# A change to a kernel

A Trainium2 kernel in raw Bass. Each change is traced through the code before it is run; then its result is given, and at the end why.

## The inputs

From the reference program:

~~~python
D_MODEL = 1024
BATCH = 1
SEQ = 1024
DEPTH = 2
N_MIXERS = 2
GRID_W = 64
N_MEM = 256
MEM_HEADS = 4
MEM_DH = 64
MEM_W = MEM_HEADS * MEM_DH
NA_HEADS = 12
NA_DH = 64
NA_W = NA_HEADS * NA_DH
WIN_H_MAX = 8
WIN_W = 16
ML_HEADS = 4
ML_DH = 192
ML_W = ML_HEADS * ML_DH
CONV_K = 5
CHUNK = 128
MIX_W = NA_W + MEM_W
N_EXPERTS = 16
N_GROUPS = 4
EXPERTS_PER_GROUP = N_EXPERTS // N_GROUPS
TOP_K = 2
D_EXPERT = 512
MOE_BLOCK = 128
ALPHA = (2 * DEPTH) ** 0.25
BETA = (8 * DEPTH) ** -0.25
LN_EPS = 1e-5
CHUNK_2 = 64
Q_BLOCK = 128
EPS = 1e-6
ROPE_THETA = 10000.0
RET_HEADS = 4
RET_HEAD_DIM = 64
RET_WIDTH = RET_HEADS * RET_HEAD_DIM
MLA_HEADS = 8
MLA_NOPE = 64
MLA_ROPE = 32
MLA_V = 64
MLA_WIDTH = MLA_HEADS * MLA_V
MLA_Q_RANK = 256
MLA_KV_RANK = 128
GLA_HEADS = 4
GLA_DK = 32
GLA_DV = 64
GLA_KWIDTH = GLA_HEADS * GLA_DK
GLA_WIDTH = GLA_HEADS * GLA_DV
GLA_GATE_RANK = 16
GLA_TAU = 16.0
MIX_WIDTH = RET_WIDTH + MLA_WIDTH + GLA_WIDTH
_drawn_inputs = setup_inputs
def setup_inputs(seed=0):
    out = dict(first_inputs(seed))
    for name, value in second_inputs(seed + 1).items():
        if name != "x":
            out[name + "_2"] = value
    return out
def setup_inputs(seed=0):
    import zlib
    import numpy as np
    out = dict(_drawn_inputs(seed))
    spreads = {}
    factors = {'mem_ln_g': 3.775,
     'mem_ln_b': 3.294,
     'na_rpb': 4.027,
     'ml_skip': 4.178,
     'norm_w_2': 6.975,
     'ada_b_2': 2.887,
     'mla_q_norm_2': 8.0,
     'w_uq_2': 2.735,
     'mla_kv_norm_2': 8.0,
     'gla_b_g2_2': 8.0,
     'gla_norm_2': 8.0,
     'final_norm_2': 2.885}
    for name, (base, spread) in spreads.items():
        noise = np.random.default_rng([zlib.crc32(name.encode()), seed]).standard_normal(out[name].shape)
        drawn = base * np.exp(spread * noise) if base else spread * noise
        out[name] = jnp.asarray(drawn.astype(out[name].dtype))
    for name, factor in factors.items():
        out[name] = (out[name] * factor).astype(out[name].dtype)
    return out
~~~

## The kernel

This version passes the check below. Parts that the changes do not touch are left out, as marked.

~~~python
from contextlib import contextmanager
import numpy as np
import concourse.bass as bass
from concourse import mybir
F32 = mybir.dt.float32
F32R = mybir.dt.float32r
I32 = mybir.dt.int32
U32 = mybir.dt.uint32
ALU = mybir.AluOpType
ACT = mybir.ActivationFunctionType
AX = mybir.AxisListType
P = 128
D = 1024
SEQ = 1024
TILES = SEQ // P
KT = D // P
BANK = 512
BANKS = 8
# ... lines 19 to 36 left out
KB = 1024
BASE = 16512
AT_X = 0
AT_XT = 32 * KB
AT_WORK = 64 * KB
# ... lines 42 to 44 left out
        self.io, self.mem = io, mem
# ... lines 46 to 55 left out
def stage(nc, *names, until_here=()):
    sems = [nc.alloc_semaphore(f"{n}_{nc.next_id()}") for n in names]
    with nc.Block() as block:
        yield block, dict(zip(names, sems))
    nc.clear_and_free_semaphores(sems + list(until_here))
    nc.all_engine_barrier()
# ... lines 62 to 64 left out
    def at(self, name, offset, shape, dtype=F32):
        self.n += 1
        size = int(np.prod(shape[1:])) * 4
        assert offset + size <= 207 * KB, (name, offset, size)
        return self.nc.alloc_sbuf_tensor_at(f"{name}_{self.n}", list(shape), dtype, offset=BASE + offset)
# ... lines 70 to 95 left out
    half = 32
# ... lines 97 to 111 left out
def copy_out(eng, dst, src, scale=None):
    if eng.engine == mybir.EngineType.Activation:
        return eng.activation(dst, src, ACT.Copy, scale=1.0 if scale is None else scale)
# ... lines 115 to 128 left out
def project(nc, core, chunks, slots, x, lows=None, highs=None, beside=None, front=None, ahead=0, modulation=None, prefetched=None):
# ... lines 130 to 138 left out
        loaded = [s["weights_loaded0"], s["weights_loaded1"]]
# ... lines 140 to 299 left out
        def _(act):
            if front:
                front.modulate(act, s)
            if split_x:
                for high, whole in zip(x.high, x.whole):
                    act.activation(high, whole, ACT.Copy).then_inc(s["x_high"], 1)
            if modulation:
                modulation.activate(act, s)
            empty(act, 1)
        if beside and beside.USES_POOL:
            @block.gpsimd
            def _(pool):
                beside.pool(pool, s)
# ... lines 313 to 315 left out
    core.const_table = core.mem.at("consts", AT_CONST, [P, CONST_COLS])
    core.const_end = AT_CONST + (CONST_COLS * 4 + 63) // 64 * 64
    at = 0
    core.c = {}
    for name, v in CONSTS.items():
        core.c[name] = core.const_table[:, at:at + v.shape[1]]
# ... lines 322 to 333 left out
        unit = 2.0 ** (e - bits + 1)
# ... lines 335 to 338 left out
    m, io = core.mem, core.io
    T = N_MEM // P
    W = AT_WORK
# ... lines 342 to 345 left out
    gain = m.at("mem_gain", W + 80 * KB, [P, KT])
    bias = m.at("mem_bias", W + 80 * KB + 64, [P, KT])
    stats = m.at("mem_stats", W + 81 * KB, [P, T, 2, 6])
    mv = m.at("mem_mv", W + 81 * KB + 128, [P, T, 2])
    rstd = m.at("mem_rstd", W + 81 * KB + 192, [P, T])
# ... lines 351 to 462 left out
            step = Steps(dve, s["steps"])
# ... lines 464 to 508 left out
        for half in range(SEQ // BANK):
# ... lines 510 to 521 left out
        self.core, self.first_job, self.last_job = core, 0, last_job
        m = core.mem
        self.turned = m.at("rpb_turned", AT_X + 20 * KB, [P, RPB_H, GRID_W])
# ... lines 525 to 566 left out
def neighbourhood(nc, core, qT, kT, v, v_odd, bias, mixT):
    m = core.mem
    units = [(r, pair) for pair in range(PAIRS) for rows in NA_GROUPS for r in rows]
    U = len(units)
    PER = 4
    KEYS = WIN_H * GRID_W
    NP = 4
# ... lines 574 to 627 left out
            def turn(u):
                pe.wait_ge(s["probs_ready"], u + 1)
                if u >= 2:
                    pe.wait_ge(s["turned_copied"], u - 1)
                for c in range(KEYS // P):
                    mm = pe.transpose(t_bank[u % 2][:, c * P:(c + 1) * P], probs[u % NP][:, c * P:(c + 1) * P], core.c["ident"])
                mm.then_inc(s["turned"], 1)
# ... lines 635 to 722 left out
def memory_attention(nc, core, qT, outT, base, weights, early):
    m = core.mem
    U = TILES
    NP = 3
    W = MEM_HEADS * N_MEM
# ... lines 728 to 739 left out
        def _(sp):
            for dst, view in weights.loads[0]:
                sp.dma_start(dst, view).then_inc(s["out_weights"], 16)
            sp.wait_ge(s["out_weights"], 16 * len(weights.loads[0]))
# ... lines 744 to 754 left out
            def turn(u):
                pe.wait_ge(s["exps_ready"], u + 1)
                for c in range(MEM_HEADS * CH):
                    if u >= 1 and c % 4 == 0:
                        pe.wait_ge(s["turned_copied"], 2 * (u - 1) + c // 4 + 1)
                    mm = pe.transpose(t_bank[c // 4][:, (c % 4) * P:(c % 4 + 1) * P], probs[:, u % NP, c * P:(c + 1) * P], core.c["ident"])
                    if c % 4 == 3:
                        mm.then_inc(s["turned"], 1)
# ... lines 763 to 826 left out
        def _(pool):
            for k in range(len(early.whole)):
                take_high(pool, early.high[k], early.whole[k]).then_inc(s["early_high"], 1)
                pool.wait_ge(s["early_high"], k + 1)
                leave_low(pool, early.low[k], early.whole[k], early.high[k]).then_inc(s["early_low"], 1)
# ... lines 832 to 846 left out
    scale = -(HEAD ** -0.5)
# ... lines 848 to 865 left out
    project(nc, core, chunks, slots, x, lows, highs, beside=BiasTable(core, before_last), ahead=2, modulation=core.modulations[0])
    bias = m.at("na_bias", AT_X, [P, 3, 2, RPB_H, GRID_W])
# ... lines 868 to 873 left out
    for half in range(2):
        raw = m.at("w_out", AT_WORK + (32 + 16 * half) * KB, [P, KT, BANK])
# ... lines 876 to 879 left out
    weights = OutWeights(loads, raws, lows, highs, False)
# ... lines 881 to 884 left out
def make_core(nc, io):
    core = Core(io, Memory(nc))
    core.psum = nc.alloc_psum_tensor("psum", [P, BANKS, BANK], F32)
    core.bank = [core.psum[:, i, :] for i in range(BANKS)]
    core.rpb_pad = nc.dram_tensor("rpb_pad", (NA_HEADS, RPB_H, 2 * GRID_W), F32, kind="Internal").ap()
    core.bias_rows = nc.dram_tensor("bias_rows", (PAIRS, P, RPB_H * GRID_W), F32, kind="Internal").ap()
    core.mod_gates = nc.dram_tensor("mod_gates", (DEPTH, D), F32, kind="Internal").ap()
    core.token_rows = nc.dram_tensor("token_rows", (SEQ, D), F32, kind="Internal").ap()
    core.expert_rows = nc.dram_tensor("expert_rows", (33 * P, D), F32, kind="Internal").ap()
    core.gate_rows = nc.dram_tensor("gate_rows", (P, 6, SEQ), F32, kind="Internal").ap()
    place_constants(core)
    core.mem_kT = core.mem.at("mem_kT", core.const_end, [P, 2, N_MEM])
    core.mem_v = core.mem.at("mem_v", core.const_end + 2 * KB, [P, N_MEM // P, MEM_W])
    core.const_end += 4 * KB
    core.router_w = core.mem.at("router_w", core.const_end + 9 * KB, [P, KT, 32])
    core.router_b = core.mem.at("router_b", core.const_end + 10 * KB, [P, N_EXPERTS])
    core.cos = core.mem.at("cos", core.const_end + 2 * KB, [P, TILES, 32])
    core.sin = core.mem.at("sin", core.const_end + 3 * KB, [P, TILES, 32])
    core.rstd = core.mem.at("rstd", core.const_end + 768, [P, TILES])
# ... lines 904 to 906 left out
TOP_K = 2
# ... lines 908 to 910 left out
class Modulation:
# ... lines 912 to 915 left out
    SUMS = 2
# ... lines 917 to 921 left out
        self.core, self.l, self.pace = core, l, pace
# ... lines 923 to 928 left out
        self.shift, self.scale = self.cols[:, 0:KT], self.cols[:, KT:2 * KT]
# ... lines 930 to 934 left out
        self.steps = 0
    def load(self, sp, s, c):
        io, l = self.core.io, self.l
# ... lines 938 to 960 left out
    def weigh(self, dve, s, n):
        if n == self.last + 4:
            self.finish(dve, s)
        for c in self.due.get(n, ()):
            self.weigh_chunk(dve, s, c)
# ... lines 966 to 995 left out
    def finish(self, dve, s):
        step = Steps(dve, s["mod_steps"])
        dve.wait_ge(s["ada_summed"], self.CHUNKS)
        dve.tensor_tensor(self.gate[:, :], self.gate_banks.rearrange("p b n -> p (b n)"), self.gate[:, :], ALU.add).then_inc(s["gate_ready"], 1)
        step.settle(dve.tensor_tensor(self.cols[:, :], self.col_bank, self.b_col[:, :], ALU.add))
        step.settle(dve.scalar_tensor_tensor(out=self.scale, in0=self.scale, scalar=1.0, in1=self.w_col[:, :], op0=ALU.add, op1=ALU.mult))
# ... lines 1002 to 1007 left out
    stats = m.at("ln_stats", top, [P, TILES, 2, 6])
    mv = m.at("ln_mv", top + 512, [P, TILES, 2])
    rstd = m.at("ln_rstd", top + 640, [P, TILES])
# ... lines 1011 to 1019 left out
        def _(sp):
            for t in range(TILES):
                sp.dma_start(x[:, t, :], source[t * P:(t + 1) * P, :]).then_inc(s[f"x_loaded{t}"], 16)
            for dst, view in weights.loads[1]:
                sp.dma_start(dst, view).then_inc(s["weights_loaded"], 16)
            sp.dma_start(g_rows[:, :], broadcast_rows(gain)).then_inc(s["vectors_loaded"], 16)
            sp.dma_start(b_rows[:, :], broadcast_rows(bias)).then_inc(s["vectors_loaded"], 16)
            for t in range(TILES):
                sp.wait_ge(s["rows_done"], t + 1)
                sp.dma_start(spill[t * P:(t + 1) * P, :], x[:, t, :]).then_inc(s["rows_stored"], 16)
            sp.wait_ge(s["rows_stored"], 16 * TILES)
# ... lines 1031 to 1066 left out
            summed = Steps(dve, s["summed"])
            measured = Steps(dve, s["measured"])
            inverted = Steps(dve, s["inverted"])
# ... lines 1070 to 1132 left out
    TILES = TILES // 2
# ... lines 1134 to 1136 left out
        self.gain, self.bias = core.io["ln_g"][layer, 1], core.io["ln_b"][layer, 1]
# ... lines 1138 to 1140 left out
        self.vectors_loaded = nc.alloc_semaphore(f"early_vectors_loaded_{layer}")
# ... lines 1142 to 1146 left out
class GatheredNorm:
    LAG = 2
# ... lines 1149 to 1151 left out
    def __init__(self, core, x, xT, picks, w, early, source, spill, following=None):
        m = core.mem
        top = core.const_end
        self.core, self.x, self.xT, self.picks, self.w, self.early = core, x, xT, picks, w, early
# ... lines 1156 to 1158 left out
        self.rstd = m.at("ln_rstd", top + 128, [P, TILES])
# ... lines 1160 to 1181 left out
        core, x, xT, diag, bufs, LAG = self.core, self.x, self.xT, self.diag, self.picks.bufs, self.LAG
        def turn(t):
            pe.wait_ge(s["rows_done"], t + 1)
            if t >= 2:
                pe.wait_ge(s["emptied"], t - 1)
            for k in range(KT):
                mm = pe.transpose(self.turn_banks(t)[:, k // 4, (k % 4) * P:(k % 4 + 1) * P], x[:, t, k * P:(k + 1) * P], core.c["ident"])
            mm.then_inc(s["turned"], 1)
# ... lines 1190 to 1205 left out
        core, x, xT, off, rstd, rms, LAG = self.core, self.x, self.xT, self.off, self.rstd, self.core.rstd, self.LAG
# ... lines 1207 to 1229 left out
        core, x, xT, w, LAG = self.core, self.x, self.xT, self.w, self.LAG
        total, off, rstd, junk, diag, rms, rms_junk = self.total, self.off, self.rstd, self.junk, self.diag, core.rstd, self.rms_junk
# ... lines 1232 to 1273 left out
def moe(nc, core, layer, x, xT, turned, following=None):
# ... lines 1275 to 1282 left out
    loaded = [[nc.alloc_semaphore(f"{part}_loaded{i}_{layer}") for part in ("gate", "up", "down")] for i in range(2)]
# ... lines 1284 to 1291 left out
        self.core, self.bufs, self.slots = core, bufs, slots
# ... lines 1293 to 1298 left out
def route(nc, core, x, xT, slots, wts, ids, bounds, parts, loaded):
# ... lines 1300 to 1329 left out
    raw = tmp([P, TOP_K, TILES])
# ... lines 1331 to 1342 left out
        def _(sp):
            load_expert(sp, parts, 0, loaded)
# ... lines 1345 to 1372 left out
        def _(act):
            act.activation(total[:, 0:1], core.c["ones"][:, 0:1], ACT.Sigmoid).then_inc(s["table_ready"], 1)
            for half in range(2):
                act.wait_ge(s["logits_ready"], half + 1)
                act.activation(partial[:, half * BANK:(half + 1) * BANK], b[3 + half][:, :], ACT.Copy).then_inc(s["logits_copied"], 1)
            act.wait_ge(s["logits_summed"], 1)
            act.activation(scores[:, :], b[0][:, 0:TE], ACT.Sigmoid).then_inc(s["scores_ready"], 1)
            act.wait_ge(s["ids_spread"], 1)
            act.activation(found[:, :], b[5][:, 0:P], ACT.Copy).then_inc(s["ids_copied"], 1)
        @block.vector
        def _(dve):
            step = Steps(dve, s["steps"])
# ... lines 1385 to 1417 left out
            step.settle(dve.tensor_tensor_scan(ends[:, :], core.c["ones"][:, 0:16], more[:, :], 0.0, ALU.add, ALU.add))
# ... lines 1419 to 1446 left out
def run_experts(nc, core, ids, bounds, parts, loaded, early, norm):
    m = core.mem
    W = parts[0]
# ... lines 1450 to 1460 left out
    PIECES = len(slices) // 3
# ... lines 1462 to 1492 left out
        def _(sp):
            for e in range(1, N_EXPERTS):
                if e == 1:
                    sp.wait_ge(s["rows_gathered"], 16)
                else:
                    sp.wait_ge(s["out_ready"], end_of(sp, e - 2) * 2 + 2)
                load_expert(sp, parts, e, loaded)
            sp.wait_ge(s["out_ready"], end_of(sp, N_EXPERTS - 2) * 2 + 2)
            early.load(sp)
            norm.sync(sp, s)
# ... lines 1503 to 1672 left out
ML_HEADS = 4
ML_DH = 192
ML_W = ML_HEADS * ML_DH
HF = ML_DH // 2
ML_TILES = ML_W // P
CONV_K = 5
DIRS = 2
STREAMS = DIRS * TILES * ML_HEADS
IEXP, CEXP, WEXP, FLOOR = range(4)
def stream(direction, chunk, head):
    return (direction * TILES + chunk) * ML_HEADS + head
def columns_of(vector):
    return vector.rearrange("(n p) -> p n", p=P)
# ... lines 1686 to 1708 left out
def ml_layer(nc, core, x, xT, rings, prefetched):
    m = core.mem
    W = AT_WORK
    slots, lows, highs = rings
    xmT = m.at("ml_xmT", W + 32 * KB, [P, ML_TILES, SEQ])
    xcT = m.at("ml_xcT", W + 64 * KB, [P, ML_TILES, SEQ])
# ... lines 1715 to 1727 left out
    jobs = [feature_jobs(0, 2, P, into(c)) for c in range(3)] + [feature_jobs(0, 2, P, keep_z(c)) for c in range(3)]
    jobs += [feature_jobs(0, 1, 16, keep_gates) + feature_jobs(16, 1, P, keep_qm(0)), feature_jobs(0, 1, P, keep_qm(1))]
    chunks = [(w[:, :, lo:hi], js) for (lo, hi), js in zip(ml_columns(core), jobs)]
    project(nc, core, chunks, slots, x_parts, lows, highs, beside=Conv(core, xmT, xcT, z_tiles), modulation=core.modulations[1], prefetched=prefetched)
    vals = m.at("ml_v", AT_XT, [P, TILES, ML_HEADS, ML_DH + 1])
    wq = HeadWeights(core)
# ... lines 1734 to 1740 stand in the diff
                 tiles_of(m.at("ml_xc_high", AT_XT, [P, ML_TILES, SEQ], F32R)) + tiles_of(m.at("ml_mem_high", W + 48 * KB, [P, 2, SEQ], F32R)))
    early = Halves(mix.whole[0:ML_TILES], mix.low[0:ML_TILES], mix.high[0:ML_TILES])
    loads, raws, lows, highs = [], [], [], []
    for half, at in enumerate((W, W + 96 * KB)):
        raw = m.at("ml_w_out", at, [P, KT, BANK])
        loads.append([(raw[:, :, :], rows_of(core.io["w_out"][1])[:, :, half * BANK:(half + 1) * BANK])])
        raws.append(tiles_of(raw))
# ... lines 1748 to 1750 left out
    weights = OutWeights(loads, raws, lows, highs, False)
    memory_attention(nc, core, qm, memT, W + 20 * KB, weights, early)
    return mix, weights
class Conv:
    USES_POOL, USES_TENSOR = False, False
# ... lines 1756 to 1759 left out
        self.core, self.xmT, self.xcT, self.z_tiles = core, xmT, xcT, z_tiles
        self.first_job = 18
        self.taps = core.mem.at("conv_w", core.const_end, [P, ML_TILES, CONV_K])
        self.bias = core.mem.at("conv_b", core.const_end + 256, [P, ML_TILES])
        self.added = 0
    def load(self, sp, s):
        io = self.core.io
        with sp.bass.allow_non_contiguous_dma(reason="a few weights a partition"):
# ... lines 1768 to 1790 left out
    def tile(self, dve, s, n):
        xmT, xcT, taps = self.xmT, self.xcT, self.taps
# ... lines 1793 to 1796 left out
        for j in others:
# ... lines 1798 to 1801 left out
            ins = dve.scalar_tensor_tensor(out=xcT[:, n, to], in0=xmT[:, n, of], scalar=taps[:, n, j:j + 1],
# ... lines 1803 to 1816 left out
def gates_and_values(nc, core, gatesT, wq, xmT, vals):
# ... lines 1818 to 1824 left out
    S = STREAMS
    H = S // 2
# ... lines 1827 to 1842 left out
    E = tile("exps", 4 * S)
# ... lines 1844 to 1852 left out
    with stage(nc, "weights_loaded", "weights_cleared", "values_ready", "values_copied", "loaded", "gates_turned", "steps", "exps", "abs_ready", "log_ready", "summands_ready", "sums_ready", "a_ready", "a_turned",
               "cummax_ready", "cummax_turned", "diag_ready", "peaks_ready", "exponents_ready", "exps_ready", "neg_ready", "neg_turned") as (block, s):
        @block.sync
        def _(sp):
            sp.dma_start(gb[:, :], broadcast_rows(core.io["ml_gate_b"][0].rearrange("g h -> (g h)"))).then_inc(s["loaded"], 16)
            wq.load(sp, s["weights_loaded"])
# ... lines 1859 to 1891 left out
        def _(act):
            act.wait_ge(s["abs_ready"], 1)
            act.activation(ab[:, :], ab[:, :], ACT.Exp, scale=-1.0).then_inc(s["exps"], 1)
            act.wait_ge(s["exps"], 1)
            act.activation(ab[:, :], ab[:, :], ACT.Ln, bias=c["ones"][:, 0:1]).then_inc(s["log_ready"], 1)
            for n, (h, t) in enumerate(pieces):
                act.wait_ge(s["values_ready"], n + 1)
                act.activation(vals[:, t, h, 0:ML_DH], bank[5 + n % v_banks][:, 0:ML_DH], ACT.Copy).then_inc(s["values_copied"], 1)
            act.wait_ge(s["exponents_ready"], 1)
            act.activation(E[:, :], E[:, :], ACT.Exp).then_inc(s["exps_ready"], 1)
        @block.vector
        def _(dve):
# ... lines 1904 to 1934 left out
            for n in range(TILES):
                for d in range(DIRS):
                    chunk = n if d == 0 else TILES - 1 - n
                    step.mark(dve.tensor_tensor(ul[:, col(d, chunk)], mc[:, col(d, chunk)], bank[3][:, col(d, chunk)], ALU.max))
                dve.wait_ge(s["steps"], step.n)
                if n < TILES - 1:
                    for d in range(DIRS):
                        chunk, after = (n, n + 1) if d == 0 else (TILES - 1 - n, TILES - 2 - n)
# ... lines 1943 to 1951 left out
            dve.tensor_tensor(E[:, FLOOR * S:(FLOOR + 1) * S], nu[:, :], b[:, :], ALU.subtract).then_inc(s["exponents_ready"], 1)
            dve.wait_ge(s["neg_turned"], 1)
            step.settle(dve.tensor_copy(nuT[:, :], bank[4][0:S, 0:P]))
        @block.gpsimd
        def _(pool):
            wq.clear(pool, s["weights_cleared"])
# ... lines 1958 to 1969 stand in the diff
        return self.order.index((kind, i))
    def two_earlier(self, kind, H, i):
        n = len(self.order) * H + self.at(kind, i) - 2
        if n < 0:
            return None
        H0, at = divmod(n, len(self.order))
        kind0, i0 = self.order[at]
        return kind0, self.count(kind0, H0, i0)
def heads(nc, core, xcT, wq, vals, table, hs):
    m = core.mem
    W = AT_WORK
    U = DIRS * TILES
    V = U - DIRS
    DV = ML_DH + 1
    qT = [m.at("ml_qT", W + at * KB, [HF, 2, SEQ]) for at in (32, 96)]
    kT = m.at("ml_kT", W + 40 * KB, [HF, 2, SEQ])
    keys = [m.at("ml_k", at, [P, TILES, ML_DH]) for at in (AT_XT + 25 * KB, W + 112 * KB)]
    decay = [m.at("r_decay", W + at * KB, [P, DIRS, TILES, P]) for at in (18, 104)]
    raw = m.at("r_raw", W + 26 * KB, [P, TILES, P])
    state = m.at("r_state", W + 48 * KB, [HF, DIRS, 2, 2, DV])
    kw = m.at("r_kw", W + 55 * KB, [P, 3, ML_DH])
# ... lines 1991 to 1996 stand in the diff
    items = HeadItems()
    def unit(h, u):
        n, d = divmod(u, DIRS)
        chunk = n if d == 0 else TILES - 1 - n
        return n, d, chunk, stream(d, chunk, h)
    def item_bank(kind, i):
        return bank[4 + items.at(kind, i) % 2]
# ... lines 2004 to 2012 stand in the diff
                earlier = items.two_earlier(kind, H, i)
                if earlier:
                    pe.wait_ge(emptied[earlier[0]], earlier[1])
                dst = item_bank(kind, i)
                if kind == "qk":
                    a, n, cols, _ = qk_of(H, i)
                    for j, f in pieces_of(H):
                        mm = pe.matmul(dst[0:HF, :], wq.of(a, H, j)[:, n * HF:(n + 1) * HF], xcT[:, f, cols], start=(j == 0), stop=(j == 1))
                    mm.then_inc(s["qk_ready"], 1)
                if kind == "keys":
# ... lines 2023 to 2026 left out
                    mm.then_inc(s["keys_ready"], 1)
# ... lines 2028 to 2031 left out
                                       start=True, stop=True)
                    mm.then_inc(s["spread_ready"], 1)
                if kind == "raw":
                    pe.wait_ge(s["qk_copied"], 8 * H + 8)
                    for chunk in range(4 * i, 4 * i + 4):
                        q = slice(chunk * P, (chunk + 1) * P)
# ... lines 2038 to 2043 stand in the diff
                for u in range(U):
                    n, d, chunk, j = unit(h, u)
                    q = slice(chunk * P, (chunk + 1) * P)
                    if u < DIRS:
                        pe.wait_ge(s["probs_ready"], DIRS * h + u + 1)
                    if U * h + u >= 2:
                        pe.wait_ge(s["num_ready"], U * h + u - 1)
                    pe.matmul(bank[u % 2][:, 0:DV], decay[h % 2][:, d, chunk, :], vals[:, chunk, h, :], start=True, stop=True).then_inc(s["intra_ready"], 1)
                    if u < V:
                        at = V * h + u
                        pe.wait_ge(s["kw_ready"], at + 1)
                        if at >= 2:
                            pe.wait_ge(s["state_ready"], at - 1)
# ... lines 2057 to 2059 left out
                        mm.then_inc(s["update_ready"], 1)
                    if u >= DIRS:
                        at = V * h + u - DIRS
                        pe.wait_ge(s["state_ready"], at + 1)
                        if at >= 2:
                            pe.wait_ge(s["carried_ready"], at - 1)
# ... lines 2066 to 2074 stand in the diff
                src = item_bank(kind, i)
                if kind == "qk":
                    a, n, cols, dst = qk_of(H, i)
                    act.wait_ge(s["qk_ready"], items.count("qk", H, i))
                    act.activation(dst[:, n, cols], src[0:HF, :], ACT.Copy, scale=k_scale if a else 1.0).then_inc(s["qk_copied"], 1)
                if kind == "keys":
                    act.wait_ge(s["keys_ready"], items.count("keys", H, i))
                    act.activation(keys[H % 2][:, 2 * i:2 * i + 2, :].rearrange("p t e -> p (t e)"), src[:, 0:2 * ML_DH], ACT.Copy,
                                   scale=k_scale).then_inc(s["keys_copied"], 1)
                if kind == "raw":
                    act.wait_ge(s["raw_ready"], items.count("raw", H, i))
# ... lines 2086 to 2102 stand in the diff
                    if i < V:
                        n, d, chunk, j = unit(h, i)
                        at = V * h + i
                        if at >= 3:
                            act.wait_ge(s["update_ready"], at - 2)
                        act.activation(kw[:, at % 3, :], keys[h % 2][:, chunk, :], ACT.Copy,
                                       scale=E[:, WEXP * S + j:WEXP * S + j + 1]).then_inc(s["kw_ready"], 1)
                    u = i - 1
                    if u >= DIRS:
                        n, d, chunk, j = unit(h, u)
                        act.wait_ge(s["inter_ready"], V * h + u - DIRS + 1)
# ... lines 2114 to 2124 stand in the diff
                dve.wait_ge(s["spread_ready"], items.count("spread", H, i))
                hidden = c["neg_future"] if i < 2 else c["neg_past"]
                dve.tensor_tensor(decay[H % 2][:, i // 2, 4 * (i % 2):4 * (i % 2) + 4, :], item_bank("spread", i).rearrange("p (c q) -> p c q", c=4),
                                  hidden.unsqueeze(1).to_broadcast([P, 4, P]), ALU.add).then_inc(s["masked"], 1)
            def weigh(H, d):
# ... lines 2130 to 2139 stand in the diff
                    n, d, chunk, j = unit(h, u)
                    if u < V:
                        at = V * h + u
                        dve.wait_ge(s["update_ready"], at + 1)
                        update = bank[6 + u % 2][0:HF, :].rearrange("p (k e) -> p k e", k=2)[:, :, 0:DV]
                        if u < DIRS:
                            if h:
                                dve.wait_ge(s["inter_ready"], V * h)
                            dve.tensor_copy(state[:, d, 1, :, :], update).then_inc(s["state_ready"], 1)
                        else:
                            dve.wait_ge(s["state_ready"], at - 1)
# ... lines 2151 to 2168 left out
                    den_step.settle(dve.reciprocal(den[:, u:u + 1], den[:, u:u + 1]))
                    if n < TILES // 2:
                        ins = dve.tensor_scalar(hs[:, chunk, h, :], num[:, u % 2, 0:ML_DH], den[:, u:u + 1], None, ALU.mult)
                    else:
                        first_u = 2 * (TILES - 1 - n) + (1 - d)
                        dve.wait_ge(s["h_ready"], U * h + first_u + 1)
# ... lines 2175 to 2252 stand in the diff
ROPE = 32
MLA_QK = NOPE + ROPE
MLA_W = 512
Q_RANK = 256
KV_RANK = 128
GLA_DK = 32
# ... lines 2259 to 2272 left out
class ModulatedFront:
# ... lines 2274 to 2283 left out
    def turn(self, pe, s):
        for n in range(2 * KT):
            half, k = divmod(n, KT)
            if k == 0:
                pe.wait_ge(s["scaled_dve"], 2 * half + 2)
                pe.wait_ge(s["scaled_act"], 2 * half + 2)
            if half:
                self.modulated(pe, s, k)
            for i in range(4):
                mm = pe.transpose(self.core.bank[k][:, i * P:(i + 1) * P], self.rows[:, 4 * half + i, k * P:(k + 1) * P], self.core.c["ident"])
            mm.then_inc(s["rows_turned"], 1)
# ... lines 2295 to 2313 left out
    def modulate(self, act, s):
        self.scale_rows(act, s, 0)
        self.scale_rows(act, s, 1)
        for n in range(2 * KT):
            half, k = divmod(n, KT)
            if half or k not in self.BY_DVE:
                act.wait_ge(s["rows_turned"], n + 1)
                act.activation(self.whole[:, half, k, :], self.core.bank[k], ACT.Identity, scale=self.mod.scale[:, k:k + 1],
                               bias=self.mod.shift[:, k:k + 1]).then_inc(s["whole_act"], 1)
# ... lines 2323 to 2344 left out
class EarlyMixers:
    USES_POOL, USES_TENSOR, BANKS = True, True, 4
# ... lines 2347 to 2399 left out
    def turn(self, pe, s, u):
        pe.wait_ge(s["rotation_steps"], 6 * (u + 1))
        pe.wait_ge(s["probs_ready"], u)
        for k in range(4):
            mm = pe.transpose(self.core.bank[4][:, k * P:(k + 1) * P], self.qk[:, u, k * P:(k + 1) * P], self.core.c["ident"])
        mm.then_inc(s["turned"], 1)
    def raw(self, pe, s, u):
# ... lines 2407 to 2481 left out
    def decay(self, dve, s, u):
# ... lines 2483 to 2492 left out
        elif u < TILES - 1:
            dve.wait_ge(s["state_ready"], u)
            for pair in range(2):
                ins = dve.scalar_tensor_tensor(out=state[:, u % 2, pair, :], in0=state[:, (u - 1) % 2, pair, :], scalar=c["ret_carry"][:, pair:pair + 1],
# ... lines 2497 to 2616 left out
def linear_and_latent(nc, core, gates, gv, mix, weights, m1, gate, Qn, Qr, knT, krT, V):
    m = core.mem
    X, W = AT_X, AT_WORK
# ... lines 2620 to 2641 left out
    def order(n):
        return sum(on_act(i) == on_act(n) for i in range(n + 1))
    def chunk(n):
# ... lines 2645 to 2654 left out
        def _(sp):
            weights.load(sp, s["uq_loaded"], s["kv_loaded"])
# ... lines 2657 to 2861 left out
class LatentGroups:
    KEEP = 3
    LAG = 2
# ... lines 2865 to 2897 left out
def latent_attention(nc, core, Qn, Qr, knT, krT, V, gate, mixT):
    m = core.mem
    X, W = AT_X, AT_WORK
    c = core.c
    PAIRS_ = MLA_HEADS // 2
    U = PAIRS_ * TILES
# ... lines 2904 to 2907 left out
    NP = len(probs)
# ... lines 2909 to 3080 left out
            def weigh(p, half):
                cols = slice(half * BANK, (half + 1) * BANK)
                dve.wait_ge(s["values_ready"], 2 * p + half + 1)
                if (p, half) != (0, 0):
                    emptied(dve, ("inv", p, 0) if half else ("inv", p - 1, 1))
                dve.tensor_tensor(tmp[:, :], o_bank, gate[:, p, cols], ALU.mult).then_inc(s["weighed"], 1)
                dve.wait_ge(s["weighed"], 2 * p + half + 1)
                dve.wait_ge(s["groups_ready"], G.number["inv", p, half] + 1)
                dve.tensor_tensor(mixT[:, p, cols], tmp[:, :], t_bank(("inv", p, half)), ALU.mult).then_inc(s["emptied_dve"], 1)
# ... lines 3090 to 3193 left out
class OutPlan:
    ORDER = (2, 3, 4, 5, 0, 1, 6, 7)
    PIECES = ((2, 3), (3, 4), (4, 6), (0, 2), (6, 8))
# ... lines 3197 to 3333 left out
            def finish(t):
                dve.wait_ge(s["root_ready"], t + 1)
                dve.reciprocal(rms[:, t:t + 1], rms[:, t:t + 1]).then_inc(s["rms_ready"], 1)
                dve.wait_ge(s["rms_ready"], t + 1)
                dve.scalar_tensor_tensor(out=x[:, t, :], in0=x[:, t, :], scalar=rms[:, t:t + 1], in1=g_rows[:, :],
                                         op0=ALU.mult, op1=ALU.mult).then_inc(s["scaled"], 1)
# ... lines 3340 to 3371 left out
def first_block(nc, core):
# ... lines 3373 to 3378 left out
    fetched = nc.alloc_semaphore("ml_first_weights")
# ... lines 3380 to 3409 left out
~~~

## The check

Each version is built for the chip and then run in the instruction-level simulator with its race detector on. The run must end, and the outputs must be finite and agree with the reference within bounds. A version can fail by a data race, a semaphore race, a deadlock, NaN or inf, wrong values, a read of memory that it has not written, or a refusal by the build. The simulator fills memory that was never written with NaN and refuses most reads of bytes that still belong to an earlier tile.

## Change 1, to the kernel above

~~~diff
--- before.py
+++ after.py
@@ -1734,7 +1734,6 @@
     hs = m.at("ml_hs", AT_X, [P, TILES, ML_HEADS, ML_DH])
     table = gates_and_values(nc, core, gatesT, wq, xmT, vals)
     heads(nc, core, xcT, wq, vals, table, hs)
-    head_norm(nc, core, hs, xcT)
     memT = m.at("ml_memT", W + 40 * KB, [P, 2, SEQ])
     mix = Halves(tiles_of(xcT) + tiles_of(memT),
                  tiles_of(m.at("ml_xc_low", W + 64 * KB, [P, ML_TILES, SEQ], F32R)) + tiles_of(m.at("ml_mem_low", W + 40 * KB, [P, 2, SEQ], F32R)),
@@ -1958,12 +1957,14 @@
     return GateTable(a, E, nuT)
 class HeadItems:
     def __init__(self):
-        self.order = [("qk", j) for j in range(8)]
-        for m in range(4):
-            self.order += [("keys", m), ("spread", m)]
-        self.order += [("raw", 0), ("raw", 1)]
         self.per_head = {"qk": 8, "keys": 4, "spread": 4, "raw": 2}
-        self.steps = [[("qk", u)] for u in range(8)] + [[("keys", m), ("spread", m)] for m in range(4)] + [[("raw", 0)], [("raw", 1)], [], []]
+        qk, keys, spread, raw = [[(kind, i) for i in range(n)] for kind, n in self.per_head.items()]
+        self.steps = [[qk[0], spread[0]], [qk[1]], [qk[2], spread[1]], [qk[3]], [qk[4], spread[2]], [qk[5]], [qk[6], spread[3]], [qk[7]],
+                      [keys[0]], [raw[0]], [raw[1]], [keys[1]], [keys[2]], [keys[3]], [], []]
+        self.order = [item for step in self.steps for item in step]
+        self.mask_at = {1: 0, 3: 1, 5: 2, 7: 3}
+        self.weigh_at = {12: 0, 14: 1}
+        self.exponents_at = {4 + n: (2 * n, 2 * n + 1) for n in range(DIRS * TILES // 2)}
     def count(self, kind, H, i):
         return self.per_head[kind] * H + i + 1
     def at(self, kind, i):
@@ -1991,6 +1992,21 @@
     carried = m.at("r_carried", W + 58 * KB, [P, 2, DV])
     num = m.at("r_num", W + 60 * KB, [P, 2, DV])
     den = m.at("r_den", W + 62 * KB, [P, U])
+    stats = m.at("hn_stats", W + 30 * KB, [P, ML_HEADS, TILES, 6])
+    mv = m.at("hn_mv", W + 30 * KB + 768, [P, ML_HEADS, TILES, 2])
+    rstd = m.at("hn_rstd", W + 31 * KB, [P, ML_HEADS, TILES])
+    gain = m.at("hn_gain", W + 31 * KB + 128, [P, ML_TILES])
+    skip = m.at("hn_skip", W + 31 * KB + 192, [P, ML_TILES])
+    spare = m.at("hn_spare", W + 31 * KB + 256, [P, 1])
+    zT = m.at("hn_z", W, [P, ML_TILES, SEQ])
+    scaled = m.at("hn_scaled", W + 40 * KB, [P, 2, SEQ])
+    LAST = ML_HEADS - 1
+    EARLY_TILES = 4
+    TURN_AT = {4: 0, 5: 1, 7: 2, 8: 3, 10: 4, 11: 5, 12: 6, 13: 7}
+    NORM_AT = {6: (0, 1), 8: (2, 3), 9: (4, 5), 10: (6, 7)}
+    SILU_AT = {3 + f: f for f in range(ML_TILES)}
+    SKIP_AT = {9: 4, 10: 5}
+    late_units = [(4, 0), (5, 0), (4, 1), (5, 1)]
     bank, c, E = core.bank, core.c, table.E
     S = STREAMS
     k_scale = ML_DH ** -0.5
@@ -2004,9 +2020,27 @@
     def qk_of(H, j):
         a, n, half = j // 4, j // 2 % 2, j % 2
         return a, n, slice(half * BANK, (half + 1) * BANK), (kT if a else qT[H % 2])
+    def features(t, f):
+        return hs[:, t].rearrange("p h d -> p (h d)")[:, f * P:(f + 1) * P]
+    def last_head_of(f):
+        return ((f + 1) * P - 1) // ML_DH
     with stage(nc, "qk_ready", "qk_copied", "keys_ready", "keys_copied", "spread_ready", "masked", "raw_ready", "raw_copied", "decayed", "probs_ready",
-               "kw_ready", "intra_ready", "update_ready", "inter_ready", "carried_ready", "num_ready", "den_steps", "state_ready", "h_ready") as (block, s):
+               "kw_ready", "intra_ready", "update_ready", "inter_ready", "carried_ready", "num_ready", "den_steps", "state_ready", "h_ready",
+               "vectors_loaded", "z_loaded", "stats_ready", "variances_ready", "deviations_ready", "inverted", "normed", "turned", "scaled", "silu_done", "skipped",
+               "pool_steps", "summed", "added", "gated") as (block, s):
         emptied = {"qk": s["qk_copied"], "keys": s["keys_copied"], "spread": s["masked"], "raw": s["raw_copied"]}
+        @block.sync
+        def _(sp):
+            with nc.allow_non_contiguous_dma(reason="a few weights a partition"):
+                sp.dma_start(gain[:, :], columns_of(core.io["ml_norm_g"][0])).then_inc(s["vectors_loaded"], 16)
+                sp.dma_start(skip[:, :], columns_of(core.io["ml_skip"][0])).then_inc(s["vectors_loaded"], 16)
+            sp.wait_ge(s["keys_ready"], 4 * ML_HEADS)
+            sp.dma_start(zT[:, 0:EARLY_TILES, :], core.gate_rows[:, 0:EARLY_TILES, :]).then_inc(s["z_loaded"], 16)
+            sp.wait_ge(s["z_loaded"], 16)
+            sp.wait_ge(s["intra_ready"], U * LAST)
+            sp.dma_start(zT[:, EARLY_TILES:, :], core.gate_rows[:, EARLY_TILES:, :]).then_inc(s["z_loaded"], 16)
+            sp.wait_ge(s["z_loaded"], 32)
+            sp.wait_ge(s["vectors_loaded"], 32)
         @block.tensor
         def _(pe):
             def prepare(H, kind, i):
@@ -2038,6 +2072,11 @@
                         for k in range(2):
                             mm = pe.matmul(dst[:, (chunk % 4) * P:(chunk % 4 + 1) * P], kT[:, k, q], qT[H % 2][:, k, q], start=(k == 0), stop=(k == 1))
                     mm.then_inc(s["raw_ready"], 1)
+            def turn(dst, f, half):
+                pe.wait_ge(s["normed"], TILES * last_head_of(f) + 4 * half + 4)
+                for k in range(4):
+                    mm = pe.transpose(dst[:, k * P:(k + 1) * P], features(4 * half + k, f), c["ident"])
+                mm.then_inc(s["turned"], 1)
             for kind, i in items.order:
                 prepare(0, kind, i)
             for h in range(ML_HEADS):
@@ -2066,9 +2105,19 @@
                         for k in range(2):
                             mm = pe.matmul(bank[2 + u % 2][:, 0:DV], qT[h % 2][:, k, q], state[:, d, n % 2, k, :], start=(k == 0), stop=(k == 1))
                         mm.then_inc(s["inter_ready"], 1)
-                    if h + 1 < ML_HEADS:
+                    if h < LAST:
                         for kind, i in items.steps[u]:
                             prepare(h + 1, kind, i)
+                    elif u in TURN_AT:
+                        k = TURN_AT[u]
+                        pe.wait_ge(s["keys_copied"], 4 * ML_HEADS)
+                        if k >= 2:
+                            pe.wait_ge(s["scaled"], k - 1)
+                        turn(bank[4 + k % 2], *divmod(k, 2))
+            pe.wait_ge(s["scaled"], 2 * EARLY_TILES)
+            pe.wait_ge(s["state_ready"], V * ML_HEADS)
+            for n, (f, half) in enumerate(late_units):
+                turn(bank[4 + n], f, half)
         @block.scalar
         def _(act):
             def copy_item(H, kind, i):
@@ -2086,17 +2135,43 @@
                     if H:
                         act.wait_ge(s["probs_ready"], DIRS * H)
                     act.activation(raw[:, 4 * i:4 * i + 4, :].rearrange("p c q -> p (c q)"), src, ACT.Copy).then_inc(s["raw_copied"], 1)
-            def exponents(H, d):
-                for chunk in range(TILES):
+            def exponents(H, u):
+                for n in items.exponents_at[u]:
+                    d, chunk = divmod(n, TILES)
                     if chunk % 4 == 0:
                         act.wait_ge(s["masked"], 4 * H + 2 * d + chunk // 4 + 1)
                     j = stream(d, chunk, H)
                     ins = act.activation(decay[H % 2][:, d, chunk, :], decay[H % 2][:, d, chunk, :], ACT.Exp, bias=table.a[:, j:j + 1])
-                ins.then_inc(s["decayed"], 1)
-            for kind, i in items.order:
-                copy_item(0, kind, i)
-            for d in range(DIRS):
-                exponents(0, d)
+                    if chunk == TILES - 1:
+                        ins.then_inc(s["decayed"], 1)
+            def prepare(H, u):
+                for kind, k in items.steps[u]:
+                    copy_item(H, kind, k)
+                if u in items.exponents_at:
+                    exponents(H, u)
+            def root(h):
+                act.wait_ge(s["variances_ready"], TILES * (h + 1))
+                act.activation(rstd[:, h, :], mv[:, h, :, 1], ACT.Sqrt, bias=c["eps_ln"]).then_inc(s["deviations_ready"], 1)
+            def finish(u):
+                if u in SILU_AT:
+                    f = SILU_AT[u]
+                    act.wait_ge(s["z_loaded"], 16 if f < EARLY_TILES else 32)
+                    act.activation(zT[:, f, :], zT[:, f, :], ACT.Silu).then_inc(s["silu_done"], 1)
+                if u in TURN_AT:
+                    k = TURN_AT[u]
+                    f, half = divmod(k, 2)
+                    act.wait_ge(s["vectors_loaded"], 32)
+                    act.wait_ge(s["turned"], k + 1)
+                    if f >= 2:
+                        act.wait_ge(s["summed"], f - 1)
+                    act.activation(scaled[:, f % 2, half * BANK:(half + 1) * BANK], bank[4 + k % 2], ACT.Copy, scale=gain[:, f:f + 1]).then_inc(s["scaled"], 1)
+                if u in SKIP_AT:
+                    f = SKIP_AT[u]
+                    act.activation(xcT[:, f, :], xcT[:, f, :], ACT.Copy, scale=skip[:, f:f + 1]).then_inc(s["skipped"], 1)
+                if u == U - 2:
+                    act.activation(spare[:, :], c["ones"][:, 0:1], ACT.Sqrt)
+            for u in range(U):
+                prepare(0, u)
             for h in range(ML_HEADS):
                 act.wait_ge(s["keys_copied"], 4 * h + 4)
                 for i in range(U + 1):
@@ -2114,11 +2189,14 @@
                         act.wait_ge(s["num_ready"], U * h + u - 1)
                         act.activation(carried[:, u % 2, :], bank[2 + u % 2][:, 0:DV], ACT.Copy,
                                        scale=E[:, IEXP * S + j:IEXP * S + j + 1]).then_inc(s["carried_ready"], 1)
-                    if u >= 0 and h + 1 < ML_HEADS:
-                        for kind, k in items.steps[u]:
-                            copy_item(h + 1, kind, k)
-                        if u in (12, 13):
-                            exponents(h + 1, u - 12)
+                    if u == DIRS and h:
+                        root(h - 1)
+                    if u >= 0:
+                        if h < LAST:
+                            prepare(h + 1, u)
+                        else:
+                            finish(u)
+            root(LAST)
         @block.vector
         def _(dve):
             def mask(H, i):
@@ -2130,10 +2208,32 @@
                 dve.wait_ge(s["raw_copied"], 2 * H + 2)
                 dve.wait_ge(s["decayed"], DIRS * H + d + 1)
                 dve.tensor_tensor(decay[H % 2][:, d, :, :], decay[H % 2][:, d, :, :], raw[:, :, :], ALU.mult).then_inc(s["probs_ready"], 1)
-            for i in range(4):
-                mask(0, i)
-            for d in range(DIRS):
-                weigh(0, d)
+            def prepare(H, u):
+                if u in items.mask_at:
+                    mask(H, items.mask_at[u])
+                if u in items.weigh_at:
+                    weigh(H, items.weigh_at[u])
+            def statistics(g):
+                h, u = divmod(g, U)
+                if g >= 0 and u >= TILES:
+                    chunk = unit(h, u)[2]
+                    dve.wait_ge(s["h_ready"], g + 1)
+                    dve.bn_stats(stats[:, h, chunk, :], hs[:, chunk, h, :]).then_inc(s["stats_ready"], 1)
+            def variance(g):
+                h, u = divmod(g, U)
+                if g >= 0 and u >= TILES:
+                    chunk = unit(h, u)[2]
+                    dve.wait_ge(s["stats_ready"], TILES * h + u - TILES + 1)
+                    dve.bn_aggr(mv[:, h, chunk, :], stats[:, h, chunk, :]).then_inc(s["variances_ready"], 1)
+            def invert(h):
+                dve.wait_ge(s["deviations_ready"], h + 1)
+                dve.reciprocal(rstd[:, h, :], rstd[:, h, :]).then_inc(s["inverted"], 1)
+            def normalise(h, ts):
+                dve.wait_ge(s["inverted"], h + 1)
+                for t in ts:
+                    dve.tensor_scalar(hs[:, t, h, :], hs[:, t, h, :], mv[:, h, t, 0:1], rstd[:, h, t:t + 1], ALU.subtract, ALU.mult).then_inc(s["normed"], 1)
+            for u in range(U):
+                prepare(0, u)
             den_step = Steps(dve, s["den_steps"])
             for h in range(ML_HEADS):
                 for u in range(U):
@@ -2175,78 +2275,44 @@
                         ins = dve.scalar_tensor_tensor(out=hs[:, chunk, h, :], in0=num[:, u % 2, 0:ML_DH], scalar=den[:, u:u + 1],
                                                        in1=hs[:, chunk, h, :], op0=ALU.mult, op1=ALU.add)
                     ins.then_inc(s["h_ready"], 1)
-                    if h + 1 < ML_HEADS:
-                        if 8 <= u < 12:
-                            mask(h + 1, u - 8)
-                        if u >= 14:
-                            weigh(h + 1, u - 14)
-def head_norm(nc, core, hs, xcT):
-    m = core.mem
-    W = AT_WORK
-    R = TILES * ML_HEADS
-    stats = m.at("hn_stats", W, [P, R, 6])
-    mv = m.at("hn_mv", W + 1 * KB, [P, R, 2])
-    rstd = m.at("hn_rstd", W + 2 * KB, [P, R])
-    gain = m.at("hn_gain", W + 3 * KB, [P, ML_TILES])
-    skip = m.at("hn_skip", W + 4 * KB, [P, ML_TILES])
-    zT = m.at("hn_z", AT_XT, [P, ML_TILES, SEQ])
-    bank = core.bank
-    with stage(nc, "loaded", "gates_loaded", "stats_ready", "variances_ready", "deviations_ready", "inverted", "tile_normed", "turned", "skipped",
-               "silu_done", "added", "gated") as (block, s):
-        @block.sync
-        def _(sp):
-            with nc.allow_non_contiguous_dma(reason="a few weights a partition"):
-                sp.dma_start(gain[:, :], columns_of(core.io["ml_norm_g"][0])).then_inc(s["loaded"], 16)
-                sp.dma_start(skip[:, :], columns_of(core.io["ml_skip"][0])).then_inc(s["loaded"], 16)
-            sp.dma_start(zT[:, :, :], core.gate_rows[:, :, :]).then_inc(s["gates_loaded"], 16)
-        @block.tensor
-        def _(pe):
-            pe.wait_ge(s["tile_normed"], TILES)
-            for n in range(2 * ML_TILES):
-                f, half = divmod(n, 2)
-                if n >= BANKS:
-                    pe.wait_ge(s["added"], n - BANKS + 1)
-                for k in range(4):
-                    mm = pe.transpose(bank[n % BANKS][:, k * P:(k + 1) * P],
-                                      hs[:, 4 * half + k].rearrange("p h d -> p (h d)")[:, f * P:(f + 1) * P], core.c["ident"])
-                mm.then_inc(s["turned"], 1)
-        @block.scalar
-        def _(act):
-            act.wait_ge(s["gates_loaded"], 16)
-            for f in range(ML_TILES):
-                act.activation(zT[:, f, :], zT[:, f, :], ACT.Silu).then_inc(s["silu_done"], 1)
-            act.wait_ge(s["variances_ready"], R)
-            act.activation(rstd[:, :], mv[:, :, 1], ACT.Sqrt, bias=core.c["eps_ln"]).then_inc(s["deviations_ready"], 1)
-            act.wait_ge(s["loaded"], 32)
-            for f in range(ML_TILES):
-                act.activation(xcT[:, f, :], xcT[:, f, :], ACT.Copy, scale=skip[:, f:f + 1]).then_inc(s["skipped"], 1)
-        @block.vector
-        def _(dve):
-            for r in range(R):
-                dve.bn_stats(stats[:, r, :], hs[:, r // ML_HEADS, r % ML_HEADS, :]).then_inc(s["stats_ready"], 1)
-            for r in range(R):
-                dve.wait_ge(s["stats_ready"], r + 1)
-                dve.bn_aggr(mv[:, r, :], stats[:, r, :]).then_inc(s["variances_ready"], 1)
-            dve.wait_ge(s["deviations_ready"], 1)
-            dve.reciprocal(rstd[:, :], rstd[:, :]).then_inc(s["inverted"], 1)
-            dve.wait_ge(s["inverted"], 1)
-            for t in range(TILES):
-                for h in range(ML_HEADS):
-                    r = t * ML_HEADS + h
-                    ins = dve.tensor_scalar(hs[:, t, h, :], hs[:, t, h, :], mv[:, r, 0:1], rstd[:, r:r + 1], ALU.subtract, ALU.mult)
-                ins.then_inc(s["tile_normed"], 1)
-            dve.wait_ge(s["loaded"], 32)
+                    g = U * h + u
+                    statistics(g - 1)
+                    variance(g - 2)
+                    if h and u == 4:
+                        invert(h - 1)
+                    if h and u in NORM_AT:
+                        normalise(h - 1, NORM_AT[u])
+                    if h < LAST:
+                        prepare(h + 1, u)
+            statistics(U * ML_HEADS - 1)
+            variance(U * ML_HEADS - 2)
+            variance(U * ML_HEADS - 1)
+            invert(LAST)
+            normalise(LAST, range(TILES))
+            dve.wait_ge(s["skipped"], 2)
+            for n, (f, half) in enumerate(late_units):
+                q = slice(half * BANK, (half + 1) * BANK)
+                dve.wait_ge(s["turned"], 2 * EARLY_TILES + n + 1)
+                dve.scalar_tensor_tensor(out=xcT[:, f, q], in0=bank[4 + n], scalar=gain[:, f:f + 1], in1=xcT[:, f, q], op0=ALU.mult, op1=ALU.add).then_inc(s["added"], 1)
             dve.wait_ge(s["silu_done"], ML_TILES)
-            for n in range(2 * ML_TILES):
-                f, half = divmod(n, 2)
-                q = slice(half * BANK, (half + 1) * BANK)
-                dve.wait_ge(s["turned"], n + 1)
-                dve.wait_ge(s["skipped"], f + 1)
-                dve.scalar_tensor_tensor(out=xcT[:, f, q], in0=bank[n % BANKS], scalar=gain[:, f:f + 1], in1=xcT[:, f, q],
-                                         op0=ALU.mult, op1=ALU.add).then_inc(s["added"], 1)
-                if half == 1:
-                    dve.wait_ge(s["added"], n + 1)
-                    dve.tensor_tensor(xcT[:, f, :], xcT[:, f, :], zT[:, f, :], ALU.mult).then_inc(s["gated"], 1)
+            dve.wait_ge(s["added"], 4)
+            dve.tensor_tensor(xcT[:, 5, :], xcT[:, 5, :], zT[:, 5, :], ALU.mult).then_inc(s["gated"], 1)
+        @block.gpsimd
+        def _(pool):
+            pool.wait_ge(s["vectors_loaded"], 32)
+            pool.wait_ge(s["keys_ready"], 4 * ML_HEADS)
+            for f in range(EARLY_TILES):
+                x = xcT[:, f, :]
+                pool.tensor_tensor(x, x, skip[:, f:f + 1].to_broadcast([P, SEQ]), ALU.mult).then_inc(s["pool_steps"], 1)
+                pool.wait_ge(s["pool_steps"], f + 1)
+                pool.wait_ge(s["scaled"], 2 * f + 2)
+                pool.tensor_tensor(x, x, scaled[:, f % 2, :], ALU.add).then_inc(s["summed"], 1)
+                pool.wait_ge(s["summed"], f + 1)
+                pool.wait_ge(s["silu_done"], f + 1)
+                pool.tensor_tensor(x, x, zT[:, f, :], ALU.mult).then_inc(s["gated"], 1)
+            pool.wait_ge(s["silu_done"], EARLY_TILES + 1)
+            pool.wait_ge(s["added"], 3)
+            pool.tensor_tensor(xcT[:, 4, :], xcT[:, 4, :], zT[:, 4, :], ALU.mult).then_inc(s["gated"], 1)
 RET_W = 256
 MLA_HEADS = 8
 NOPE = 64
~~~

### Trace

1. Hunks in order.
 - `ml_layer`: the call to `head_norm` goes.
 - `HeadItems`: new `steps`, `order` flattened from them, plus `mask_at`, `weigh_at`, `exponents_at`.
 - `heads` tiles: `hn_stats`..`hn_spare` at W+30..31.3 KB, `hn_z` at W (24 KB), `hn_scaled` at W+40 KB (8 KB).
 - Stage: fifteen new semaphores; a sync block loads `gain`, `skip`, `zT`.
 - Tensor: `turn` into banks 4..7. Scalar: `prepare`, `root`, `finish`. Vector: `statistics`, `variance`, `invert`, `normalise`, late units. Gpsimd: new block.
 - `head_norm` is removed.

2. Space. `r_raw` is [P,8,128] fp32 = 4 KB at W+26..30 KB, so `hn_stats` starts at its end. stats 4·8·6·4 = 768 B; mv 256 B, ending at W+31 KB; rstd 128 B; gain and skip 24 B each; spare 4 B. qT[0] is 8 KB at W+32. `scaled` is 8 KB at W+40..48, exactly kT. `state` begins at W+48. `zT` covers W..W+24 KB; decay[0] is 2·8·128·4 = 8 KB at W+18..26, so tiles 0–3 take W..16 KB, tile 4 W+16..20, tile 5 W+20..24. Tiles 4 and 5 overlap decay[0].

3. Does decay[0] still live when `zT[:,4:]` is loaded? LAST = 3 uses decay[1]; decay[0] belongs to heads 0 and 2. Head 2's last reads are intra matmuls, U·3 = 48 in all by then. sync waits `intra_ready >= U*LAST` = 48, closing reads. Earlier writes by act and dve were read by those matmuls.

4. What lies at W..W+18 KB? `wq` (HeadWeights) is unprinted; the load waits `keys_ready >= 16`, the last weight use if keys is the last qk/keys item of head 3. In the new order all `qk` items precede `keys[0]`, and keys[3] is last of the weight users, on one PE queue. MATMULs complete in program order, so `keys_ready` 16 covers qk too. The gate table `E`, `a`, `nuT` placement is unprinted; in the old code head_norm put small tiles at W..W+4 KB after heads, while z sat at AT_XT. The table lies at an unseen address; `spread` items read `nuT` and E is read throughout. `xmT` at W+32 KB was overlaid by qT already. No verdict can rest on E's address.

5. kT against `scaled`. kT is read by `raw` matmuls. For head 3 these precede keys[1] in the order: steps[9], [10] are raw, steps[11..13] keys[1..3]. ACT writes `scaled` first after `turned >= 1`; PE issues turn 0 after raw of head 3 and completes in order. ACT's own earlier kT writes were read by PE. Closed by `turned`.

6. Item order hazards. order = qk0, spread0, qk1, qk2, spread1, ..., qk7, keys0, raw0, raw1, keys1..3: 18 items, 8+4+2+4, even. Banks alternate by position 4 + at%2. `two_earlier` derives from order, with count semantics. For `emptied` to work, the count of each kind must be in issue order per kind: yes. `raw` waits `qk_copied >= 8H+8`. No cycle: ACT copies qk in the same order. The emptying of spread is done by dve mask at u = 1, 3, 5, 7.

7. Prologue deadlock walk, H = 0. PE: qk0 (bank 4), spread0 (5), qk1 (4, waits qk_copied 1), qk2 (5, waits masked 1), spread1 (4, waits qk_copied 2)... ACT, prepare(0,u): u=0 copies qk0; u=1 qk1; u=2 qk2; u=3 qk3; u=4 qk4, then exponents (0,1), waiting masked 1 at n=0. DVE masks 0..3 in its loop, each waiting `spread_ready`. exponents_at: u=4+n for n 0..7, u=4..11. n=4 chunk boundary at u=6 waits masked 2, d=1 at u=8 masked 3, u=10 masked 4. spread3 is in step 6. Fine. DVE u=12: weigh 0 waits raw_copied 2 and decayed 1 (u=7); u=14 weigh 1. ACT raw at u=9, 10. No cycle.

8. Steady state, h to h+1. PE step u prepares after the unit's matmuls. ACT at i does kw for unit i, carried for u=i-1, then prepare(h+1,u). DVE unit u, then prepare. Take head h, u=1: mask 0 of h+1 writes decay[(h+1)%2], last read by head h-1's intra matmuls; what orders it? spread_ready of this item comes from PE after those matmuls: closed. ACT raw copy waits `probs_ready >= 2H`: weigh of head H done, so raw is free. PE spread1 at step 2 needs two_earlier = qk1, fine. PE at step 3, qk3: position 5, two earlier at position 3 = qk2. PE at step 4: qk4; sequence: 0 qk0,1 s0,2 qk1,3 qk2,4 s1,5 qk3,6 qk4,7 s2,8 qk5,9 qk6,10 s3,11 qk7,12 k0,13 raw0,14 raw1,15 k1,16 k2,17 k3. qk3 (5) waits on qk2; qk4 (6) waits s1's mask, at DVE u=3. DVE reaches u=3's mask after finishing unit 3, whose matmuls PE issues before step 4. PE at step 4 first issues unit 4, then qk4. Good; qk2 in step 2 waits mask 0, DVE u=1. Good.

9. Does PE step 9 raw0 (position 13, waits k... 11 = qk7's copy, ACT prepare at u=7) block? ACT at i=8 does kw 8, waits update at-2, carried 7 waits inter of 7: PE already issued. Also raw waits qk_copied 8H+8, same. k1 at step 11 waits raw0 copied: ACT u=9, needs `probs_ready >= 2H`, done. kT rewriting: head H+1's qk4 copy overwrites kT, read by head H raw matmuls. ACT waits qk_ready from a later PE matmul. Closed. qT[H%2] was read by head H-2's inter matmuls, earlier on PE. keys[H%2] was last read by ACT itself for kw of head H-2; the write waits keys_ready; those reads incremented kw_ready, which PE waited on before update matmuls. Closed.

10. The PE intra matmul of head h+1, unit 0 waits `probs_ready >= 2h+3`; decay's weigh_at 12 and 14 fill that. A DVE in-place weigh after ACT's `decayed`: fine. decayed fires at chunk 7: n=7 (u=7) and n=15 (u=11).

11. Last head, PE turns. turn at u=4, k=0: f=0, last_head_of(0) = 127//192 = 0, normed ≥ 4. f=1: 255//192 = 1; f=2: 383//192 = 1; f=3: 511//192 = 2; f=4: 639//192 = 3; f=5: 3. Turns k=2,3 (u=7,8) need normed 8+4=12, 16: heads 0, 1. k=4,5 (u=10,11) f=2: 12, 16. k=6,7 (u=12,13) need 16+4 = 20, 24: head 2. DVE normalises head 2 in head 3 at u=6,8,9,10: 18, 20, 22, 24. k=6 needs 20 at DVE u=8, k=7 needs 24 at u=10. PE at 12, 13 follows. Acyclic. The early counts are met before u=4.

12. Banks 4 and 5 at turn 0: `keys_copied >= 16` covers k1..k3. raw items were copied before k3 by ACT's order, and k1, k2 waited on the raw banks. k≥2 waits `scaled >= k-1`: right bank, since scaled order follows k. ACT finish(4) happens at i=5, waiting turned 1; PE's u=5 unit precedes turn 1. For turn 2 at u=7, ACT scaled 1 at u=4. ok. ACT finish(13) at i=14; summed for f≥2 needs pool: f=2 waits summed 1, f=3 waits summed 2. Pool's f=1 sum precedes waits on `silu_done` 1 (finish u=3), fine: summed 1 needs scaled 2 (u=5). Summed 2 requires gating f=0 first, silu 1 available. For f=3, pool needs scaled 4 (u=8); done. `scaled[:, f%2]` reuse: summed f-1 means pool finished reading f-2. Correct.

13. SILU_AT u=3..8. silu f=4 at u=7 waits z_loaded 32; sync waits intra_ready 48 then loads. No dependence on PE progress beyond head 3. `z_loaded`: DMA 1 is awaited before the second is issued, so no shared-count ambiguity. `vectors_loaded` is waited only at 32, the full sum of two DMAs. Does a wait of 32 while both fly matter? Only the total meets it.

14. SKIP on ACT at u=9, 10 for xcT tiles 4 and 5: the last xcT readers are PE qk/keys matmuls of head 3, keys_ready 16 waited by ACT in copy. `vectors_loaded` was waited at u=4. Pool waits keys_ready 16 also.

15. ACT root(h-1) at i=3 waits variances_ready 8h. variance for g = 16h-1 is called when DVE is at g+2 = 16h+1, i.e. u=1 of head h. ACT i=3 has already supplied kw 3 and carried 2 (it falls after carried u=2). DVE unit 1 needs nothing further. DVE invert at u=4 waits deviations; DVE units 3, 4 need ACT carried 3, 4? The invert follows unit 4, with carried 4 at ACT i=5, after root. Fine. For ACT's root at u=2, DVE must have done u=1: needs only kw up to 1. Closed.

16. Which hs are final when statistics reads? u ≥ 8 means n ≥ 4, the second write. `statistics(g-1)` waits h_ready g, then bn_stats; variance waits 8h+u-7. Counts in order. All 8 chunks are covered: u=8..15. normalise reads mv after invert waits on deviations, which followed variances. The in-place normalise of head h-1 in head h touches disjoint columns. `bn_stats` on [P,192] matches the removed form. mv[:,h,:,1] has step 2.

17. Late units: `scaled >= 8`, `state_ready >= V*4` so DVE finished reading update banks 6, 7; turned 9..12; normed 24+4, 24+8. `late_units` order (4,0),(5,0),(4,1),(5,1): DVE added 3 = f 4 complete for pool; 4 for f 5. But banks 6, 7's update copies, then state_ready covers the reads; is the last state write really state_ready-counted? `V*h+...` is incremented per u<V, so 56. Closed.

18. Pool tile 4 waits added 3 and silu_done 5: ok. DVE f=5 waits silu 6. Is there a semaphore race on `added`, `silu_done`, `gated`? `gated` is incremented by pool and dve, never waited. `skipped` only ACT. `scaled` ACT. Pool's `tensor_tensor` with broadcast [P,1] operand step 0: SBUF, legal in kind. Same-engine x writes: pool waits pool_steps, then summed. `spare` Sqrt increments nothing and nobody reads it.

19. A remaining question is `zT` tile 0..3 at W..16 KB against the gate table and `wq`, whose addresses are not printed, and whether `hn_stats` from W+30 KB collides with anything in that gap: likewise not shown. `raw` ends at 30 and qT begins at 32, so among heads' printed tiles the gap is free. `late` memory_attention starts in a new stage after the barrier.

20. The act's carried write and `rstd` read in root(LAST): variances 32 come after the DVE loop; DVE invert(LAST) follows. PE late turns wait normed. All engines end. The stage's `root(LAST)` follows finish(15).

21. Nothing printed fails. The riskiest access is the second `zT` load over decay[0], closed by `sp.wait_ge(s["intra_ready"], U * LAST)`; the `scaled` reuse of kT is closed by `turned`. The residual doubt is the unprinted placement of `wq` and the table. The forecast is a pass.

Verdict before the run: it passes the check (chance of passing: 77 in 100).

### Result

The version passed the check. It also gave the right result on a Trainium2 chip.

## Why change 1 passed

A near version failed with a semaphore race:

~~~text
SemaphoreRace: Activation (I-16495) waits for semaphore $141 z_loaded_15046 >= 16, which can be met by SP (I-15066) (incremented it to 16) and also by SP (I-15068) (incremented it to 32): on hardware the wait may pass after either.
~~~

From that version to this one:

~~~diff
--- before.py
+++ after.py
@@ -2037,4 +2037,5 @@
             sp.wait_ge(s["keys_ready"], 4 * ML_HEADS)
             sp.dma_start(zT[:, 0:EARLY_TILES, :], core.gate_rows[:, 0:EARLY_TILES, :]).then_inc(s["z_loaded"], 16)
+            sp.wait_ge(s["z_loaded"], 16)
             sp.wait_ge(s["intra_ready"], U * LAST)
             sp.dma_start(zT[:, EARLY_TILES:, :], core.gate_rows[:, EARLY_TILES:, :]).then_inc(s["z_loaded"], 16)
~~~

The easiest place to break is the split load of `zT`: two DMAs raise the one semaphore `z_loaded`, and ACT tests its intermediate value with `act.wait_ge(s["z_loaded"], 16 if f < EARLY_TILES else 32)`.

The line that keeps it right is `sp.wait_ge(s["z_loaded"], 16)`, between the first `sp.dma_start` into `zT` and `sp.wait_ge(s["intra_ready"], U * LAST)`. SP issues the second load only after the first has given its full 16, so the first load alone carries the count to 16.

The near version differs only by lacking that line. Its message says the ACT wait for 16 can be met by SP I-15066 or by I-15068. `intra_ready >= 48` orders the second load after matmuls, not after the first load.

The rule is in the message and in the Trainium skill's page on DMA: engines post their increments independently, so with two DMAs in flight on one semaphore a count can be filled partly by the later one. Silu could then read tiles 0 to 3 before they have landed. That outcome on a chip was not run for the near version.

`vectors_loaded` also has two DMAs in flight, but every wait on it is for 32, which needs both in full.

The trace in hindsight. The forecast was right. Step 13 decided it: "DMA 1 is awaited before the second is issued" is the very point on which the near version fails. Step 21 ranked another access as riskiest, the second `zT` load over `decay[0]`.

Steps 8, 12 and 20 contain false words. Step 8: "`probs_ready >= 2H`: weigh of head H done"; a count of 2H means heads 0 to H-1 are weighed, which is still enough to free `raw`. Step 12: "Pool's f=1 sum precedes waits on `silu_done` 1"; it is the f=0 sum that precedes that wait, and the f=1 sum comes after it. Step 20: "`rstd` read in root(LAST)"; that activation reads `mv` and writes `rstd`, and the order the step gives still holds.

Steps 4 and 19 left open the unprinted addresses of `wq` and the gate table. The pass settles for the simulator that the new tiles do not disturb them.

To carry over. When a change splits one load into two DMAs on one semaphore and a consumer waits for the intermediate count, check that the issuing engine waits for the first DMA's full count before it issues the second, or that the second is ordered after the consumer's wait.
